# A change to a kernel

A Trainium2 kernel in Tile. Each change is traced through the code before it is run; then its result is given, and at the end why.

## The inputs

From the reference program:

~~~python
D_MODEL = 1024
BATCH = 1
SEQ = 512
DEPTH = 2
HEAD_DIM = 64
A_HEADS = 4
DILATED_PATTERNS = ((128, 1), (512, 4), (2048, 16))
WIN_BLOCK = 64
B_HEADS = 8
MLA_Q_LORA = 384
MLA_KV_LORA = 256
MLA_NOPE = 64
MLA_ROPE = 32
MLA_V = 64
ROPE_THETA = 10000.0
C_HEADS = 4
DIFF_QK = 32
DIFF_V = 64
D_FF = 2816
QUERY_BLOCK = 128
EPS = 1e-6
NEG_INF = -1e30
A_COLS = 3 * A_HEADS * HEAD_DIM
B_COLS = MLA_Q_LORA + MLA_KV_LORA + MLA_ROPE
C_COLS = 2 * (C_HEADS * 2 * DIFF_QK) + C_HEADS * DIFF_V
N_IN = A_COLS + B_COLS + C_COLS
D_MIX = A_HEADS * HEAD_DIM + B_HEADS * MLA_V + C_HEADS * DIFF_V
kernel_name = "hybrid_dilated_mla_diff_macaron_encoder"
_drawn_inputs = setup_inputs
def setup_inputs(seed: int = 0) -> dict:
    key = jax.random.key(seed)
    ks = iter(jax.random.split(key, 32))
    f32 = jnp.float32
    def dense(shape, fan_in):
        return jax.random.normal(next(ks), shape, f32) * (fan_in ** -0.5)
    def gain(shape):
        return 1.0 + 0.02 * jax.random.normal(next(ks), shape, f32)
    return {
        "x": jax.random.normal(next(ks), (BATCH, SEQ, D_MODEL), f32),
        "positions": jnp.broadcast_to(jnp.arange(SEQ, dtype=jnp.int32), (BATCH, SEQ)),
        "ffn1_norm": gain((DEPTH, D_MODEL)),
        "ffn1_w_gate": dense((DEPTH, D_MODEL, D_FF), D_MODEL),
        "ffn1_w_up": dense((DEPTH, D_MODEL, D_FF), D_MODEL),
        "ffn1_w_down": dense((DEPTH, D_FF, D_MODEL), D_FF),
        "mix_norm": gain((DEPTH, D_MODEL)),
        "w_in": dense((DEPTH, D_MODEL, N_IN), D_MODEL),
        "mla_q_norm": gain((DEPTH, MLA_Q_LORA)),
        "mla_w_uq": dense((DEPTH, MLA_Q_LORA, B_HEADS * (MLA_NOPE + MLA_ROPE)), MLA_Q_LORA),
        "mla_kv_norm": gain((DEPTH, MLA_KV_LORA)),
        "mla_w_ukv": dense((DEPTH, MLA_KV_LORA, B_HEADS * (MLA_NOPE + MLA_V)), MLA_KV_LORA),
        "diff_lambda_q1": 0.1 * jax.random.normal(next(ks), (DEPTH, DIFF_QK), f32),
        "diff_lambda_k1": 0.1 * jax.random.normal(next(ks), (DEPTH, DIFF_QK), f32),
        "diff_lambda_q2": 0.1 * jax.random.normal(next(ks), (DEPTH, DIFF_QK), f32),
        "diff_lambda_k2": 0.1 * jax.random.normal(next(ks), (DEPTH, DIFF_QK), f32),
        "diff_head_norm": gain((DEPTH, DIFF_V)),
        "w_out": dense((DEPTH, D_MIX, D_MODEL), D_MIX),
        "ffn2_norm": gain((DEPTH, D_MODEL)),
        "ffn2_w_gate": dense((DEPTH, D_MODEL, D_FF), D_MODEL),
        "ffn2_w_up": dense((DEPTH, D_MODEL, D_FF), D_MODEL),
        "ffn2_w_down": dense((DEPTH, D_FF, D_MODEL), D_FF),
        "final_norm": gain((D_MODEL,)),
    }
def setup_inputs(seed=0):
    import zlib
    import numpy as np
    out = dict(_drawn_inputs(seed))
    spreads = {}
    factors = {'ffn1_norm': 4.17,
     'mix_norm': 2.944,
     'mla_q_norm': 8.0,
     'mla_kv_norm': 8.0,
     'diff_lambda_k2': 4.032,
     'diff_head_norm': 5.375,
     'ffn2_norm': 5.408,
     'final_norm': 2.741}
    for name, (base, spread) in spreads.items():
        noise = np.random.default_rng([zlib.crc32(name.encode()), seed]).standard_normal(out[name].shape)
        drawn = base * np.exp(spread * noise) if base else spread * noise
        out[name] = __import__('jax').numpy.asarray(drawn.astype(out[name].dtype))
    for name, factor in factors.items():
        out[name] = (out[name] * factor).astype(out[name].dtype)
    return out
~~~

## The kernel

This version passes the check below.

~~~python
import math
from contextlib import ExitStack
from functools import partial
import numpy as np
import concourse.bass as bass
import concourse.tile as tile
from concourse import mybir
F32 = mybir.dt.float32
F32R = mybir.dt.float32r
I32 = mybir.dt.int32
AF = mybir.ActivationFunctionType
ALU = mybir.AluOpType
AX = mybir.AxisListType
P = 128
D = 1024
S = 512
DEPTH = 2
DFF = 2816
KD = D // P
QC = S // P
NJ = DFF // P
HJ = NJ // 2
EPS = 1e-6
A_SLOPE = [2.0 ** -(2 * i + 1) for i in range(4)]
C_SLOPE = [2.0 ** -(2 * i + 2) for i in range(4)]
BIG = 3.0e38
G_F1, G_MIX, G_F2, G_FIN, G_Q, G_KV, G_DH = 0, 16, 32, 48, 56, 62, 66
NG = 68
C_ID, C_BONES, C_ONES, C_INV, C_SGN, C_CSC, C_ASC = 0, 128, 256, 384, 385, 386, 388
NCONST = 390
class Kern:
    def __init__(self, ctx, tc, io, out):
        self.tc = tc
        self.nc = tc.nc
        self.io = io
        self.out = out
        pool = lambda name, bufs, **kw: ctx.enter_context(tc.tile_pool(name=name, bufs=bufs, **kw))
        self.keep = pool("keep", 1)
        self.slots = pool("slots", 44)
        self.big = pool("big", 7)
        self.wraw = pool("wraw", 3)
        self.whi = pool("whi", 3)
        self.wlo = pool("wlo", 3)
        self.small = pool("small", 12)
        self.dram = pool("dram", 1, space=bass.MemoryType.DRAM)
        self.psum = pool("psum", 8, space=bass.MemoryType.PSUM)
        self.n = 0
        self.nd, self.ba = [], [[] for _ in range(4)]
    def name(self, s):
        self.n += 1
        return f"{s}_{self.n}"
    def slot(self, s, dt=F32, parts=P):
        return self.slots.tile([parts, S], dt, tag="s", name=self.name(s))
    def pair(self, s):
        return self.slot(s + "h", F32R), self.slot(s + "l", F32R)
    def bigt(self, s, shape, dt=F32):
        return self.big.tile(shape, dt, tag="b", name=self.name(s))
    def ps(self, s):
        return self.psum.tile([P, S], F32, tag="ps", name=self.name(s))
    def col(self, s, n=1):
        return self.small.tile([P, n], F32, tag=f"c{n}", name=self.name(s))
    def stream(self, blocks):
        self.blocks = blocks
        self.loaded = {}
        self.halves = {}
        self.nload = self.nsplit = self.nget = 0
        self.advance()
    def advance(self):
        nc = self.nc
        while self.nload < len(self.blocks) and self.nload < self.nget + 3:
            src = self.blocks[self.nload]
            t = self.wraw.tile(list(src.shape), F32, tag="w", name=self.name("wr"))
            nc.sync.dma_start(t, src)
            self.loaded[self.nload] = t
            self.nload += 1
        while self.nsplit < self.nload and self.nsplit < self.nget + 2:
            t = self.loaded.pop(self.nsplit)
            hi = self.whi.tile(list(t.shape), F32R, tag="w", name=self.name("wh"))
            lo = self.wlo.tile(list(t.shape), F32R, tag="w", name=self.name("wl"))
            nc.scalar.copy(hi, t)
            nc.vector.tensor_tensor(lo, t, hi.bitcast(F32), ALU.subtract)
            self.halves[self.nsplit] = (hi, lo)
            self.nsplit += 1
    def weight(self):
        self.advance()
        w = self.halves.pop(self.nget)
        self.nget += 1
        return w
    def mm3(self, ps, a, b, first, last):
        mm = self.nc.tensor.matmul
        mm(ps, a[0], b[0], start=first, stop=False)
        mm(ps, a[0], b[1], start=False, stop=False)
        mm(ps, a[1], b[0], start=False, stop=last)
    def split(self, src, s, scale=None):
        hi, lo = self.pair(s)
        nc = self.nc
        if scale is None:
            nc.scalar.copy(hi, src)
            nc.vector.tensor_tensor(lo, src, hi.bitcast(F32), ALU.subtract)
        else:
            nc.scalar.activation(hi, src, AF.Copy, scale=scale)
            nc.vector.scalar_tensor_tensor(lo, src, scale, hi.bitcast(F32), ALU.mult, ALU.subtract)
        return hi, lo
    class Norm:
        pass
    def norm_chunk(self, nm, src, gain):
        nc = self.nc
        if gain is not None:
            nm.xg.append(self.split(src, "xg", gain))
        sq = self.slot("sq")
        nc.scalar.activation(sq, src, AF.Square)
        if nm.acc is None:
            nm.acc = sq
        else:
            nc.gpsimd.tensor_tensor(nm.acc, nm.acc, sq, ALU.add)
    def new_norm(self):
        nm = Kern.Norm()
        nm.xg, nm.acc, nm.r = [], None, None
        return nm
    def rstd(self, acc, ones, dim, keep=None):
        nc = self.nc
        s = self.split(acc, "ss")
        ps = self.ps("ssq")
        nc.tensor.matmul(ps, ones, s[0], start=True, stop=False)
        nc.tensor.matmul(ps, ones, s[1], start=False, stop=True)
        v = self.slot("var")
        nc.vector.tensor_scalar(v, ps, 1.0 / dim, EPS, ALU.mult, ALU.add)
        y = self.slot("y")
        nc.scalar.activation(y, v, AF.Ln)
        nc.scalar.activation(y, y, AF.Exp, scale=-0.5)
        t = self.slot("nt")
        nc.vector.tensor_tensor(t, y, y, ALU.mult)
        nc.vector.tensor_tensor(t, t, v, ALU.mult)
        nc.vector.tensor_scalar(t, t, -0.5, 1.5, ALU.mult, ALU.add)
        r = self.slot("r")
        nc.vector.tensor_tensor(r, t, y, ALU.mult)
        return r
    def rcol(self, r):
        nc = self.nc
        ps = self.ps("rc")
        for t in range(QC):
            nc.tensor.transpose(ps[:, t * P:(t + 1) * P], r[:, t * P:(t + 1) * P], self.ident)
        c = self.col("rcol", 4)
        nc.vector.tensor_copy(c, ps.rearrange("p (t c) -> p t c", t=QC)[:, :, 0])
        return c
    def setup(self):
        nc, io, keep = self.nc, self.io, self.keep
        self.x = []
        self.gains = keep.tile([P, NG], F32, name="gains")
        nc.scalar.dma_start(self.gains, io["gains"])
        for k in range(KD):
            t = keep.tile([P, S], F32, name=f"x{k}")
            nc.scalar.dma_start(t, io["xT"][:, k, :])
            self.x.append(t)
        cst = keep.tile([P, NCONST], F32, name="cst")
        nc.scalar.dma_start(cst, io["consts"])
        self.ident = cst[:, C_ID:C_ID + P]
        self.cst = cst
        rep = keep.tile([P, 256], F32R, name="rep")
        nc.vector.tensor_copy(rep, cst[:, C_BONES:C_BONES + 256])
        self.bones = rep[:, 0:P]
        self.ones = rep[:, P:2 * P]
    def setup_angles(self):
        nc, io, keep = self.nc, self.io, self.keep
        cst = self.cst
        self.posr = keep.tile([P, S], I32, name="posr")
        nc.sync.dma_start(self.posr, io["pos"].partition_broadcast(P))
        self.posc = keep.tile([P, QC], I32, name="posc")
        nc.sync.dma_start(self.posc, io["posc"])
        ang = self.slot("ang")
        nc.vector.tensor_copy(ang, self.posr)
        nc.vector.tensor_scalar(ang, ang, cst[:, C_INV:C_INV + 1], None, ALU.mult)
        kk = self.slot("kk")
        magic = 1.5 * 2.0 ** 23
        nc.vector.tensor_scalar(kk, ang, 1.0 / (2 * math.pi), magic, ALU.mult, ALU.add)
        nc.vector.tensor_scalar(kk, kk, magic, None, ALU.subtract)
        c1 = 6.28125
        c2 = float(np.float32(np.floor((2 * math.pi - c1) * 2.0 ** 21) / 2.0 ** 21))
        c3 = 2 * math.pi - c1 - c2
        for c in (c1, c2, c3):
            nc.vector.scalar_tensor_tensor(ang, kk, -c, ang, ALU.mult, ALU.add)
        lim = 3.1415925
        nc.vector.tensor_scalar(ang, ang, lim, -lim, ALU.min, ALU.max)
        self.sinT = keep.tile([P, S], F32, name="sinT")
        self.cosT = keep.tile([P, S], F32, name="cosT")
        nc.scalar.activation(self.sinT, ang, AF.Sin)
        nc.vector.tensor_scalar(self.sinT, self.sinT, cst[:, C_SGN:C_SGN + 1], None, ALU.mult)
        nc.scalar.activation(kk, ang, AF.Sin, scale=0.5)
        nc.vector.tensor_tensor(kk, kk, kk, ALU.mult)
        nc.vector.tensor_scalar(self.cosT, kk, -2.0, 1.0, ALU.mult, ALU.add)
    def setup_bias(self, q):
        nc = self.nc
        d, f, nd = self.slot("di", I32), self.slot("df"), self.slot("nd")
        nc.gpsimd.tensor_tensor(d, self.posr, self.posc[:, q:q + 1].broadcast_to([P, S]), ALU.subtract)
        nc.vector.tensor_copy(f, d)
        nc.vector.scalar_tensor_tensor(nd, f, -1.0, f, ALU.mult, ALU.min)
        t = self.dram.tile([P, S], F32, name=f"nd{q}")
        nc.gpsimd.dma_start(t, nd)
        self.nd.append(t)
        for h in range(4):
            b = self.slot("bi")
            nc.gpsimd.dma_start(b, self.io["lncm"][h, :, q, :])
            nc.gpsimd.tensor_tensor(b, b, nd, ALU.add)
            t = self.dram.tile([P, S], F32, name=f"ba{h}_{q}")
            nc.gpsimd.dma_start(t, b)
            self.ba[h].append(t)
    def ffn_blocks(self, l, f):
        out = []
        for h in range(2):
            for j in range(HJ):
                for g in range(2):
                    out.append(self.io["wgu"][l, f, h * HJ + j, :, g])
            for m in range(KD):
                out.append(self.io["wdn"][l, f, h, m, :, 0:6])
                out.append(self.io["wdn"][l, f, h, m, :, 6:11])
        return out
    def ffn(self, nm, done, tasks=()):
        nc = self.nc
        r = rh = None
        tasks = list(tasks)
        for half in range(2):
            hh = [self.bigt("hh", [P, 4, S], F32R) for _ in range(3)]
            hl = [self.bigt("hl", [P, 4, S], F32R) for _ in range(3)]
            for j in range(HJ):
                pss = []
                for g in range(2):
                    w = self.weight()
                    ps = self.ps("gu")
                    for k in range(KD):
                        self.mm3(ps, (w[0][:, k, :], w[1][:, k, :]), nm.xg[k], k == 0, k == KD - 1)
                    pss.append(ps)
                    if r is None:
                        nc.scalar.preload_act_table_set("natural_log_exp_and_others")
                        r = self.rstd(nm.acc, self.ones, D)
                        rh = self.slot("rh")
                        nc.vector.tensor_scalar(rh, r, 0.5, None, ALU.mult)
                if tasks and j % 2:
                    tasks.pop(0)()
                t1 = self.slot("t1")
                nc.vector.tensor_tensor(t1, pss[0], r, ALU.mult)
                nc.scalar.activation(t1, t1, AF.Silu)
                nc.vector.tensor_tensor(t1, pss[1], t1, ALU.mult)
                a, b = j // 4, j % 4
                nc.scalar.copy(hh[a][:, b, :], t1)
                nc.vector.tensor_tensor(hl[a][:, b, :], t1, hh[a][:, b, :].bitcast(F32), ALU.subtract)
            if half == 1:
                nm.xg = None
            for m in range(KD):
                ps = self.ps("dn")
                for c in range(2):
                    w = self.weight()
                    for i in range(6 - c):
                        k = 6 * c + i
                        a, b = k // 4, k % 4
                        self.mm3(ps, (w[0][:, i, :], w[1][:, i, :]), (hh[a][:, b, :], hl[a][:, b, :]),
                                 k == 0, k == HJ - 1)
                t = self.slot("dt")
                nc.vector.tensor_tensor(t, ps, rh, ALU.mult)
                nc.vector.tensor_tensor(self.x[m], self.x[m], t, ALU.add)
                if half == 1:
                    done(m)
    def scores(self, q, k, rows, qc):
        ps = self.ps("sc")
        c = slice(qc * P, (qc + 1) * P)
        self.mm3(ps, (q[0][rows, c], q[1][rows, c]), (k[0][rows, :], k[1][rows, :]), True, True)
        return ps
    def biased_max(self, ps, bias, scale):
        p, nm = self.slot("p"), self.col("nm")
        self.nc.vector.tensor_tensor_reduce(p, ps, bias, -scale, BIG, ALU.add, ALU.min, accum_out=nm)
        return p, p, nm, -1.0
    def plain_max(self, ps):
        nm = self.col("nm")
        self.nc.vector.tensor_reduce(nm, ps, AX.X, ALU.max, negate=True)
        return None, ps, nm, 1.0
    def exp(self, e):
        p, src, nm, scale = e
        if p is None:
            p = self.slot("p")
        s = self.col("s")
        self.nc.scalar.activation(p, src, AF.Exp, bias=nm, scale=scale, accum_out=s)
        return p, s
    def new_pt(self):
        return (self.bigt("pth", [P, QC, S], F32R), self.bigt("ptl", [P, QC, S], F32R))
    def turn(self, u, pt):
        nc = self.nc
        ps = self.ps("tr")
        for k in range(QC):
            c = slice(k * P, (k + 1) * P)
            nc.tensor.transpose(ps[:, c], u["p"][:, c], self.ident)
        c = slice(u["qc"] * P, (u["qc"] + 1) * P)
        u["t"] = (pt[0][:, :, c], pt[1][:, :, c], ps.rearrange("p (k c) -> p k c", k=QC))
    def turned_hi(self, u):
        hi, lo, src = u["t"]
        self.nc.scalar.copy(hi, src)
    def turned_lo(self, u):
        hi, lo, src = u["t"]
        self.nc.vector.tensor_tensor(lo, src, hi.bitcast(F32), ALU.subtract)
    def weigh(self, v, par, pt, o, odd):
        nc = self.nc
        ps = self.ps("av")
        c = slice(odd * P, (odd + 1) * P)
        for k in range(QC):
            nc.tensor.matmul(ps, v[:, par, k, c], pt[0][:, k, :], start=(k == 0), stop=False)
            nc.tensor.matmul(ps, v[:, par, k, c], pt[1][:, k, :], start=False, stop=(k == QC - 1))
        mine, other = (slice(64, 128), slice(0, 64)) if odd else (slice(0, 64), slice(64, 128))
        nc.scalar.copy(o[mine, :], ps[other, :])
        nc.vector.tensor_tensor(o[mine, :], ps[mine, :], o[mine, :], ALU.add)
    def put_v(self, v, par0, npar, kc, ps, rc):
        nc = self.nc
        src = ps.rearrange("p (a e c) -> p a e c", e=2, c=64)
        dst = v[:, par0:par0 + npar, kc, :].rearrange("p a (f c) -> p a f c", f=4)
        hi = dst[:, :, 0:4:3, :]
        lo = dst[:, :, 1:3, :]
        nc.scalar.activation(hi, src, AF.Copy, scale=rc)
        for e in range(2):
            nc.vector.scalar_tensor_tensor(lo[:, :, e, :], src[:, :, e, :], rc, hi[:, :, e, :].bitcast(F32),
                                           ALU.mult, ALU.subtract)
    def mix_blocks(self, l):
        io = self.io
        out = [io["wf"][l, t] for t in range(4)]
        out += [io["wv"][l, :, 2 * i:2 * i + 2] for i in range(4)]
        out += [io["wf"][l, t] for t in range(4, 13)]
        out += [io["wkpe"][l]]
        out += [io["wkvv"][l]]
        out += [io["wuq"][l, :, 4:6], io["wkvn"][l], io["wuq"][l, :, 0:2], io["wuq"][l, :, 2:4]]
        out += [io["wo"][l, m] for m in range(KD)]
        return out
    def project(self, nm, r, scale=None):
        nc = self.nc
        w = self.weight()
        ps = self.ps("pj")
        for k in range(KD):
            self.mm3(ps, (w[0][:, k, :], w[1][:, k, :]), nm.xg[k], k == 0, k == KD - 1)
        if nm.r is None:
            nm.r = self.rstd(nm.acc, self.ones, D)
            nm.rc = self.rcol(nm.r)
        t = self.slot("pt")
        nc.vector.tensor_tensor(t, ps, nm.r, ALU.mult)
        return t
    def rope(self, t, n, s):
        nc = self.nc
        sh = self.slot("rsh")
        nc.vector.stream_shuffle(sh[0:n], t[0:n], list(range(16, 32)) + list(range(16)))
        o = self.slot(s)
        nc.gpsimd.tensor_tensor(sh[0:n], sh[0:n], self.sinT[0:n], ALU.mult)
        nc.gpsimd.tensor_tensor(t[0:n], t[0:n], self.cosT[0:n], ALU.mult)
        nc.gpsimd.tensor_tensor(o[0:n], t[0:n], sh[0:n], ALU.add)
        hi, lo = self.pair(s)
        nc.scalar.copy(hi[0:n], o[0:n])
        nc.vector.tensor_tensor(lo[0:n], o[0:n], hi[0:n].bitcast(F32), ALU.subtract)
        return hi, lo
    def mix(self, l, nm, done):
        nc, io = self.nc, self.io
        g = self.gains
        lam_init = 0.8 - 0.6 * math.exp(-0.3 * l)
        nc.scalar.preload_act_table_set("natural_log_exp_and_others")
        lv = self.slot("lv")
        nc.scalar.dma_start(lv[:, 0:128], io["lams"][l:l + 1, :].partition_broadcast(P))
        e = self.col("le", 2)
        lam = self.col("lam", 2)
        junk = self.slot("junk")
        for i in range(2):
            nc.vector.tensor_tensor_reduce(junk[:, 0:32], lv[:, 64 * i:64 * i + 32], lv[:, 64 * i + 32:64 * i + 64],
                                           1.0, 0.0, ALU.mult, ALU.add, accum_out=e[:, i:i + 1])
        nc.scalar.activation(e, e, AF.Exp)
        nc.vector.tensor_tensor(lam[:, 0:1], e[:, 1:2], e[:, 0:1], ALU.subtract)
        nc.vector.tensor_scalar(lam[:, 0:1], lam[:, 0:1], lam_init, None, ALU.subtract)
        nc.vector.tensor_scalar(lam[:, 1:2], g[:, G_DH + l:G_DH + l + 1], 1.0 - lam_init, None, ALU.mult)
        nlam, gdh = lam[:, 0:1], lam[:, 1:2]
        aq, ak = [], []
        for t in range(2):
            aq.append(self.split(self.project(nm, None), "aq", self.cst[:, C_ASC + t:C_ASC + t + 1]))
        for t in range(2):
            ak.append(self.split(self.project(nm, None), "ak"))
        va = self.bigt("va", [P, 2, QC, 256], F32R)
        vc = self.bigt("vc", [P, 2, QC, 256], F32R)
        pv = [self.ps("pv") for _ in range(QC)]
        for i in range(4):
            w = self.weight()
            for t in range(QC):
                c = slice(t * P, (t + 1) * P)
                for kk in range(2):
                    k = 2 * i + kk
                    self.mm3(pv[t], (nm.xg[k][0][:, c], nm.xg[k][1][:, c]), (w[0][:, kk, :], w[1][:, kk, :]),
                             k == 0, k == KD - 1)
        for t in range(QC):
            self.put_v(va, 0, 2, t, pv[t][:, 0:256], nm.rc[:, t:t + 1])
            self.put_v(vc, 0, 2, t, pv[t][:, 256:512], nm.rc[:, t:t + 1])
        nq, nkv = self.new_norm(), self.new_norm()
        for t in range(3):
            self.norm_chunk(nq, self.project(nm, None), g[:, G_Q + 3 * l + t:G_Q + 3 * l + t + 1])
        for t in range(2):
            self.norm_chunk(nkv, self.project(nm, None), g[:, G_KV + 2 * l + t:G_KV + 2 * l + t + 1])
        cq, ck = [], []
        for t in range(2):
            cq.append(self.split(self.project(nm, None), "cq", self.cst[:, C_CSC + t:C_CSC + t + 1]))
        for t in range(2):
            ck.append(self.split(self.project(nm, None), "ck"))
        w = self.weight()
        ps = self.ps("kpe")
        for k in range(KD):
            self.mm3(ps[0:32], (w[0][:, k, :], w[1][:, k, :]), nm.xg[k], k == 0, k == KD - 1)
        kt = self.slot("kt")
        nc.vector.tensor_tensor(kt[0:32], ps[0:32], nm.r[0:32], ALU.mult)
        krot = self.rope(kt, 32, "krot")
        nm.xg = nm.r = nm.acc = None
        mixed = {}
        units, prep = [], {}
        outs = {}
        def middle(u):
            rs = []
            for p, s in u["e"]:
                ri = self.col("ri")
                nc.vector.reciprocal(ri, s)
                rs.append(ri)
            p = u["p"] = u["e"][0][0]
            if len(rs) == 2:
                nc.vector.tensor_tensor(rs[1], rs[1], nlam, ALU.mult)
            for (q, s), ri in zip(u["e"], rs):
                nc.gpsimd.tensor_scalar(q, q, ri, 1.0, ALU.mult, ALU.mult)
            if len(rs) == 2:
                nc.gpsimd.tensor_tensor(p, p, u["e"][1][0], ALU.add)
        def head_a(h):
            pr, odd = divmod(h, 2)
            rows = slice(64 * odd, 64 * odd + 64)
            st = {}
            def load(u):
                u["b"] = self.slot("bias")
                nc.sync.dma_start(u["b"], self.ba[h][u["qc"]])
            def front(u):
                u["e"] = [self.biased_max(self.scores(aq[pr], ak[pr], rows, u["qc"]), u["b"], A_SLOPE[h])]
            def post():
                if not odd:
                    outs["a", pr] = self.slot("oa")
                o = outs["a", pr]
                self.weigh(va, pr, st["pt"], o, odd)
                if odd:
                    mixed[pr] = self.split(o, "ma")
            return st, load, front, post
        def head_c(h):
            pr, odd = divmod(h, 2)
            st = {}
            def load(u):
                u["b"] = self.slot("bias")
                nc.sync.dma_start(u["b"], self.nd[u["qc"]])
            def front(u):
                u["e"] = []
                for c in range(2):
                    rows = slice(64 * odd + 32 * c, 64 * odd + 32 * c + 32)
                    u["e"].append(self.biased_max(self.scores(cq[pr], ck[pr], rows, u["qc"]), u["b"], C_SLOPE[h]))
            def post():
                if not odd:
                    outs["c", pr] = self.slot("oc")
                o = outs["c", pr]
                self.weigh(vc, pr, st["pt"], o, odd)
                if odd:
                    sq = self.slot("sq")
                    nc.scalar.activation(sq, o, AF.Square)
                    r = self.rstd(sq, self.bones, 64)
                    nc.vector.scalar_tensor_tensor(o, o, gdh, r, ALU.mult, ALU.mult)
                    mixed[6 + pr] = self.split(o, "mc")
            return st, load, front, post
        bt = {}
        def prep_norm():
            bt["rq"] = self.rstd(nq.acc, self.ones, 384)
            nc.vector.tensor_scalar(bt["rq"], bt["rq"], 96 ** -0.5, None, ALU.mult)
            bt["rkv"] = self.rstd(nkv.acc, self.ones, 256)
            bt["rkc"] = self.rcol(bt["rkv"])
        def prep_v(t):
            if t == 0:
                bt["wv"] = self.weight()
                bt["vb"] = [self.bigt("vb", [P, 2, QC, 256], F32R) for _ in range(2)]
            w = bt["wv"]
            c = slice(t * P, (t + 1) * P)
            ps = self.ps("pv")
            for k in range(2):
                self.mm3(ps, (nkv.xg[k][0][:, c], nkv.xg[k][1][:, c]), (w[0][:, k, :], w[1][:, k, :]), k == 0, k == 1)
            for i in range(2):
                self.put_v(bt["vb"][i], 0, 2, t, ps[:, 256 * i:256 * i + 256], bt["rkc"][:, t:t + 1])
        def prep_rope(t):
            if t == 0:
                bt["wr"] = self.weight()
                bt["qrot"] = []
            w = bt["wr"]
            ps = self.ps("qr")
            for k in range(3):
                self.mm3(ps, (w[0][:, t, k, :], w[1][:, t, k, :]), nq.xg[k], k == 0, k == 2)
            qt = self.slot("qt")
            nc.vector.tensor_tensor(qt, ps, bt["rq"], ALU.mult)
            bt["qrot"].append(self.rope(qt, P, "qrot"))
        def prep_pair(pr):
            if pr == 0:
                bt["wk"] = self.weight()
            if pr % 2 == 0:
                bt["wq"] = self.weight()
            wk, wq, qrot = bt["wk"], bt["wq"], bt["qrot"]
            ps = self.ps("qn")
            for k in range(3):
                self.mm3(ps, (wq[0][:, pr % 2, k, :], wq[1][:, pr % 2, k, :]), nq.xg[k], k == 0, k == 2)
            qe = self.slot("qe")
            nc.vector.tensor_tensor(qe, ps, bt["rq"], ALU.mult)
            qe = self.split(qe, "qe")
            ps = self.ps("kn")
            for k in range(2):
                self.mm3(ps, (wk[0][:, pr, k, :], wk[1][:, pr, k, :]), nkv.xg[k], k == 0, k == 1)
            ke = self.slot("ke")
            nc.vector.tensor_tensor(ke, ps, bt["rkv"], ALU.mult)
            ke = self.split(ke, "ke")
            qo, ko = self.pair("qo"), self.pair("ko")
            for i in range(2):
                b = 64 * (pr % 2)
                for dst, src in ((qo[i][0:64], qe[i][64:128]), (ko[i][0:64], ke[i][64:128]),
                                 (qe[i][64:96], qrot[pr // 2][i][b:b + 32]),
                                 (qo[i][64:96], qrot[pr // 2][i][b + 32:b + 64]),
                                 (ke[i][64:96], krot[i][0:32]), (ko[i][64:96], krot[i][0:32])):
                    nc.sync.dma_start(dst.bitcast(F32), src.bitcast(F32))
            bt["qk", 2 * pr], bt["qk", 2 * pr + 1] = (qe, ke), (qo, ko)
        def head_b(h):
            pr, odd = divmod(h, 2)
            st = {}
            def front(u):
                q, k = bt["qk", h]
                u["e"] = [self.plain_max(self.scores(q, k, slice(0, 96), u["qc"]))]
            def post():
                if not odd:
                    outs["b", pr] = self.slot("ob")
                o = outs["b", pr]
                self.weigh(bt["vb"][pr // 2], pr % 2, st["pt"], o, odd)
                if odd:
                    mixed[2 + pr] = self.split(o, "mb")
            return st, None, front, post
        units = []
        for hd in [head_a(h) for h in range(4)] + [head_c(h) for h in range(4)] + [head_b(h) for h in range(8)]:
            for qc in range(QC):
                units.append({"qc": qc, "head": hd})
        prep = {15: [prep_norm], 22: [partial(prep_rope, 0)], 23: [partial(prep_rope, 1)]}
        for t in range(4):
            prep[17 + t] = [partial(prep_v, t)]
        for pr in range(4):
            prep.setdefault(26 + 8 * pr, []).append(partial(prep_pair, pr))
        n = len(units)
        at = lambda j: units[j] if 0 <= j < n else None
        for i in range(-6, n + 3):
            for f in prep.get(i, ()):
                f()
            u = at(i + 5)
            if u and u["head"][1]:
                u["head"][1](u)
            u = at(i + 1)
            if u:
                middle(u)
            u = at(i + 2)
            if u:
                u["e"] = [self.exp(e) for e in u["e"]]
            u = at(i)
            if u:
                st = u["head"][0]
                if u["qc"] == 0:
                    st["pt"] = self.new_pt()
                self.turn(u, st["pt"])
                self.turned_hi(u)
            u = at(i - 1)
            if u:
                self.turned_lo(u)
            u = at(i + 3)
            if u:
                u["head"][2](u)
            u = at(i - 2)
            if u and u["qc"] == QC - 1:
                u["head"][3]()
        order = [0, 1, 6, 7, 2, 3, 4, 5]
        for m in range(KD):
            w = self.weight()
            ps = self.ps("po")
            for i, k in enumerate(order):
                self.mm3(ps, (w[0][:, k, :], w[1][:, k, :]), mixed[k], i == 0, i == KD - 1)
            nc.vector.tensor_tensor(self.x[m], self.x[m], ps, ALU.add)
            done(m)
    def run(self):
        nc, g = self.nc, self.gains_cols
        blocks = []
        for l in range(DEPTH):
            blocks += self.ffn_blocks(l, 0) + self.mix_blocks(l) + self.ffn_blocks(l, 1)
        self.setup()
        self.stream(blocks)
        nm = self.new_norm()
        for k in range(KD):
            self.norm_chunk(nm, self.x[k], g(G_F1, k))
        def follow(base):
            nxt = self.new_norm()
            return nxt, (lambda m: self.norm_chunk(nxt, self.x[m], None if base is None else g(base, m)))
        for l in range(DEPTH):
            nxt, done = follow(G_MIX + 8 * l)
            tasks = [self.setup_angles] + [partial(self.setup_bias, q) for q in range(QC)] if l == 0 else []
            self.ffn(nm, done, tasks)
            nm = nxt
            nxt, done = follow(G_F2 + 8 * l)
            self.mix(l, nm, done)
            nm = nxt
            nxt, done = follow(G_F1 + 8 * (l + 1) if l + 1 < DEPTH else None)
            self.ffn(nm, done)
            nm = nxt
        r = self.rstd(nm.acc, self.ones, D)
        for k in range(KD):
            o = self.slot("out")
            nc.vector.scalar_tensor_tensor(o, self.x[k], g(G_FIN, k), r, ALU.mult, ALU.mult)
            nc.sync.dma_start(self.out[:, k, :], o)
    def gains_cols(self, base, k):
        return self.gains[:, base + k:base + k + 1]
def emit(tc, io, out):
    with ExitStack() as ctx, tc.manual_schedule():
        Kern(ctx, tc, io, out).run()
def host_layout(inp):
    f = {k: np.asarray(v) for k, v in inp.items()}
    ca = np.ascontiguousarray
    a = {}
    a["xT"] = ca(f["x"][0].T.reshape(KD, P, S).transpose(1, 0, 2))
    pos = f["positions"].astype(np.int32, copy=False)
    a["pos"] = ca(pos.reshape(1, S))
    a["posc"] = ca(pos.reshape(QC, P).T)
    def gu(w):
        return w.reshape(DEPTH, KD, P, NJ, P).transpose(0, 3, 2, 1, 4)
    a["wgu"] = ca(np.stack([np.stack([gu(f[n + "_w_gate"]), gu(f[n + "_w_up"])], axis=3)
                            for n in ("ffn1", "ffn2")], axis=1))
    a["wdn"] = ca(np.stack([f[n + "_w_down"].reshape(DEPTH, 2, HJ, P, KD, P).transpose(0, 1, 4, 3, 2, 5)
                            for n in ("ffn1", "ffn2")], axis=1))
    w = f["w_in"].reshape(DEPTH, KD, P, -1).transpose(0, 2, 1, 3)
    feats = [0, 128, 256, 384] + [768 + P * i for i in range(5)] + [1440 + P * i for i in range(4)]
    a["wf"] = ca(np.stack([w[..., c:c + P] for c in feats], axis=1))
    a["wkpe"] = ca(w[..., 1408:1440])
    a["wv"] = ca(np.concatenate([w[..., 512:768], w[..., 1952:2208]], axis=-1))
    uq = f["mla_w_uq"].reshape(DEPTH, 3, P, 8, 96)
    nope = uq[..., :64].reshape(DEPTH, 3, P, 4, P)
    rope = uq[..., 64:].reshape(DEPTH, 3, P, 2, P)
    a["wuq"] = ca(np.concatenate([nope, rope], axis=3).transpose(0, 2, 3, 1, 4))
    ukv = f["mla_w_ukv"].reshape(DEPTH, 2, P, 8, 128)
    a["wkvn"] = ca(ukv[..., :64].reshape(DEPTH, 2, P, 4, P).transpose(0, 2, 3, 1, 4))
    a["wkvv"] = ca(ukv[..., 64:].reshape(DEPTH, 2, P, 512).transpose(0, 2, 1, 3))
    a["wo"] = ca(f["w_out"].reshape(DEPTH, KD, P, KD, P).transpose(0, 3, 2, 1, 4))
    def cols(v):
        return v.reshape(-1, P).T
    dh = f["diff_head_norm"]
    a["gains"] = ca(np.concatenate([
        cols(f["ffn1_norm"]), cols(f["mix_norm"]), cols(f["ffn2_norm"]), cols(f["final_norm"]),
        cols(f["mla_q_norm"]), cols(f["mla_kv_norm"]), np.concatenate([dh, dh], axis=1).T], axis=1))
    a["lams"] = ca(np.concatenate([f["diff_lambda_q1"], f["diff_lambda_k1"],
                                   f["diff_lambda_q2"], f["diff_lambda_k2"]], axis=1))
    c = np.zeros((P, NCONST), np.float32)
    p = np.arange(P)
    c[:, C_ID:C_ID + P] = np.eye(P)
    c[:, C_BONES:C_BONES + P] = (p[:, None] // 64) == (p[None, :] // 64)
    c[:, C_ONES:C_ONES + P] = 1.0
    inv = np.float32(10000.0) ** (-np.arange(16, dtype=np.float32) / np.float32(16))
    c[:, C_INV] = inv[p % 16]
    c[:, C_SGN] = np.where(p % 32 < 16, -1.0, 1.0)
    for t in range(2):
        c[:, C_CSC + t] = [32 ** -0.5 / C_SLOPE[2 * t + i // 64] for i in range(P)]
        c[:, C_ASC + t] = [0.125 / A_SLOPE[2 * t + i // 64] for i in range(P)]
    a["consts"] = c
    d = np.abs(np.arange(S)[:, None] - np.arange(S)[None, :])
    n = (d <= 64) * 1 + ((d % 4 == 0) & (d <= 256)) * 1 + (d % 16 == 0) * 1
    ln = np.where(n > 0, np.log(np.maximum(n, 1)), -1e30).astype(np.float32)
    ln = ln.reshape(QC, P, S).transpose(1, 0, 2)
    a["lncm"] = np.stack([ln * np.float32(1.0 / s) for s in A_SLOPE])
    return a
def kernel(**inputs):
    import concourse.bacc as _bacc
    from concourse.bass_utils import run_bass_kernel_spmd as _run
    nc = _bacc.Bacc("TRN2", target_bir_lowering=False, num_devices=1)
    arrays, io = {}, {}
    for name, a in host_layout(inputs).items():
        arrays[f"in_{name}_dram"] = a
        io[name] = nc.dram_tensor(f"in_{name}_dram", a.shape, mybir.dt.from_np(a.dtype), kind="ExternalInput").ap()
    out = nc.dram_tensor("out_0_dram", (P, KD, S), F32, kind="ExternalOutput").ap()
    with tile.TileContext(nc) as tc:
        emit(tc, io, out)
    r = _run(nc, [arrays], core_ids=[0])
    y = r.results[0]["out_0_dram"]
    return np.ascontiguousarray(y.transpose(1, 0, 2).reshape(1, D, S).transpose(0, 2, 1))
~~~

## The check

Each version is built for the chip and then run in the instruction-level simulator with its race detector on. The run must end, and the outputs must be finite and agree with the reference within bounds. A version can fail by a data race, a semaphore race, a deadlock, NaN or inf, wrong values, a read of memory that it has not written, or a refusal by the build. The simulator fills memory that was never written with NaN and refuses most reads of bytes that still belong to an earlier tile. Tile gives a tile its slot at its first write; tiles of one tag take their slots in the order in which the code first writes them, while other ready work may be reordered; a deadlock over slots is found when the kernel is built.

## Change 1, to the kernel above

~~~diff
--- before.py
+++ after.py
@@ -1,6 +1,5 @@
 import math
 from contextlib import ExitStack
-from functools import partial
 import numpy as np
 import concourse.bass as bass
 import concourse.tile as tile
@@ -28,6 +27,12 @@
 NG = 68
 C_ID, C_BONES, C_ONES, C_INV, C_SGN, C_CSC, C_ASC = 0, 128, 256, 384, 385, 386, 388
 NCONST = 390
+def finish(steps):
+    while True:
+        try:
+            next(steps)
+        except StopIteration as e:
+            return e.value
 class Kern:
     def __init__(self, ctx, tc, io, out):
         self.tc = tc
@@ -36,11 +41,11 @@
         self.out = out
         pool = lambda name, bufs, **kw: ctx.enter_context(tc.tile_pool(name=name, bufs=bufs, **kw))
         self.keep = pool("keep", 1)
-        self.slots = pool("slots", 44)
+        self.slots = pool("slots", 48)
         self.big = pool("big", 7)
         self.wraw = pool("wraw", 3)
-        self.whi = pool("whi", 3)
-        self.wlo = pool("wlo", 3)
+        self.whi = pool("whi", 2)
+        self.wlo = pool("wlo", 2)
         self.small = pool("small", 12)
         self.dram = pool("dram", 1, space=bass.MemoryType.DRAM)
         self.psum = pool("psum", 8, space=bass.MemoryType.PSUM)
@@ -117,17 +122,24 @@
         nm = Kern.Norm()
         nm.xg, nm.acc, nm.r = [], None, None
         return nm
-    def rstd(self, acc, ones, dim, keep=None):
-        nc = self.nc
-        s = self.split(acc, "ss")
+    def rstd_steps(self, acc, ones, dim):
+        nc = self.nc
+        hi, lo = self.pair("ss")
+        nc.scalar.copy(hi, acc)
+        yield
+        nc.vector.tensor_tensor(lo, acc, hi.bitcast(F32), ALU.subtract)
+        yield
         ps = self.ps("ssq")
-        nc.tensor.matmul(ps, ones, s[0], start=True, stop=False)
-        nc.tensor.matmul(ps, ones, s[1], start=False, stop=True)
+        nc.tensor.matmul(ps, ones, hi, start=True, stop=False)
+        nc.tensor.matmul(ps, ones, lo, start=False, stop=True)
+        yield
         v = self.slot("var")
         nc.vector.tensor_scalar(v, ps, 1.0 / dim, EPS, ALU.mult, ALU.add)
+        yield
         y = self.slot("y")
         nc.scalar.activation(y, v, AF.Ln)
         nc.scalar.activation(y, y, AF.Exp, scale=-0.5)
+        yield
         t = self.slot("nt")
         nc.vector.tensor_tensor(t, y, y, ALU.mult)
         nc.vector.tensor_tensor(t, t, v, ALU.mult)
@@ -135,6 +147,14 @@
         r = self.slot("r")
         nc.vector.tensor_tensor(r, t, y, ALU.mult)
         return r
+    def rstd(self, acc, ones, dim):
+        return finish(self.rstd_steps(acc, ones, dim))
+    def split_steps(self, src, s):
+        hi, lo = self.pair(s)
+        self.nc.scalar.copy(hi, src)
+        yield
+        self.nc.vector.tensor_tensor(lo, src, hi.bitcast(F32), ALU.subtract)
+        return hi, lo
     def rcol(self, r):
         nc = self.nc
         ps = self.ps("rc")
@@ -192,18 +212,26 @@
         nc = self.nc
         d, f, nd = self.slot("di", I32), self.slot("df"), self.slot("nd")
         nc.gpsimd.tensor_tensor(d, self.posr, self.posc[:, q:q + 1].broadcast_to([P, S]), ALU.subtract)
+        yield
         nc.vector.tensor_copy(f, d)
         nc.vector.scalar_tensor_tensor(nd, f, -1.0, f, ALU.mult, ALU.min)
+        yield
         t = self.dram.tile([P, S], F32, name=f"nd{q}")
         nc.gpsimd.dma_start(t, nd)
         self.nd.append(t)
         for h in range(4):
             b = self.slot("bi")
             nc.gpsimd.dma_start(b, self.io["lncm"][h, :, q, :])
+            yield
             nc.gpsimd.tensor_tensor(b, b, nd, ALU.add)
             t = self.dram.tile([P, S], F32, name=f"ba{h}_{q}")
             nc.gpsimd.dma_start(t, b)
             self.ba[h].append(t)
+    def setup_all(self):
+        self.setup_angles()
+        for q in range(QC):
+            yield
+            yield from self.setup_bias(q)
     def ffn_blocks(self, l, f):
         out = []
         for h in range(2):
@@ -214,10 +242,9 @@
                 out.append(self.io["wdn"][l, f, h, m, :, 0:6])
                 out.append(self.io["wdn"][l, f, h, m, :, 6:11])
         return out
-    def ffn(self, nm, done, tasks=()):
+    def ffn(self, nm, done, task=None):
         nc = self.nc
         r = rh = None
-        tasks = list(tasks)
         for half in range(2):
             hh = [self.bigt("hh", [P, 4, S], F32R) for _ in range(3)]
             hl = [self.bigt("hl", [P, 4, S], F32R) for _ in range(3)]
@@ -234,8 +261,8 @@
                         r = self.rstd(nm.acc, self.ones, D)
                         rh = self.slot("rh")
                         nc.vector.tensor_scalar(rh, r, 0.5, None, ALU.mult)
-                if tasks and j % 2:
-                    tasks.pop(0)()
+                if task and half + j > 1 and next(task, 1):
+                    task = None
                 t1 = self.slot("t1")
                 nc.vector.tensor_tensor(t1, pss[0], r, ALU.mult)
                 nc.scalar.activation(t1, t1, AF.Silu)
@@ -246,6 +273,8 @@
             if half == 1:
                 nm.xg = None
             for m in range(KD):
+                if task and next(task, 1):
+                    task = None
                 ps = self.ps("dn")
                 for c in range(2):
                     w = self.weight()
@@ -302,16 +331,20 @@
         for k in range(QC):
             nc.tensor.matmul(ps, v[:, par, k, c], pt[0][:, k, :], start=(k == 0), stop=False)
             nc.tensor.matmul(ps, v[:, par, k, c], pt[1][:, k, :], start=False, stop=(k == QC - 1))
+        yield
         mine, other = (slice(64, 128), slice(0, 64)) if odd else (slice(0, 64), slice(64, 128))
         nc.scalar.copy(o[mine, :], ps[other, :])
+        yield
         nc.vector.tensor_tensor(o[mine, :], ps[mine, :], o[mine, :], ALU.add)
-    def put_v(self, v, par0, npar, kc, ps, rc):
+        yield
+    def put_v(self, v, kc, ps, rc):
         nc = self.nc
         src = ps.rearrange("p (a e c) -> p a e c", e=2, c=64)
-        dst = v[:, par0:par0 + npar, kc, :].rearrange("p a (f c) -> p a f c", f=4)
+        dst = v[:, :, kc, :].rearrange("p a (f c) -> p a f c", f=4)
         hi = dst[:, :, 0:4:3, :]
         lo = dst[:, :, 1:3, :]
         nc.scalar.activation(hi, src, AF.Copy, scale=rc)
+        yield
         for e in range(2):
             nc.vector.scalar_tensor_tensor(lo[:, :, e, :], src[:, :, e, :], rc, hi[:, :, e, :].bitcast(F32),
                                            ALU.mult, ALU.subtract)
@@ -337,17 +370,19 @@
         t = self.slot("pt")
         nc.vector.tensor_tensor(t, ps, nm.r, ALU.mult)
         return t
-    def rope(self, t, n, s):
+    def rope_steps(self, t, n, s):
         nc = self.nc
         sh = self.slot("rsh")
         nc.vector.stream_shuffle(sh[0:n], t[0:n], list(range(16, 32)) + list(range(16)))
-        o = self.slot(s)
+        yield
         nc.gpsimd.tensor_tensor(sh[0:n], sh[0:n], self.sinT[0:n], ALU.mult)
         nc.gpsimd.tensor_tensor(t[0:n], t[0:n], self.cosT[0:n], ALU.mult)
-        nc.gpsimd.tensor_tensor(o[0:n], t[0:n], sh[0:n], ALU.add)
+        nc.gpsimd.tensor_tensor(t[0:n], t[0:n], sh[0:n], ALU.add)
+        yield
         hi, lo = self.pair(s)
-        nc.scalar.copy(hi[0:n], o[0:n])
-        nc.vector.tensor_tensor(lo[0:n], o[0:n], hi[0:n].bitcast(F32), ALU.subtract)
+        nc.scalar.copy(hi[0:n], t[0:n])
+        yield
+        nc.vector.tensor_tensor(lo[0:n], t[0:n], hi[0:n].bitcast(F32), ALU.subtract)
         return hi, lo
     def mix(self, l, nm, done):
         nc, io = self.nc, self.io
@@ -384,8 +419,8 @@
                     self.mm3(pv[t], (nm.xg[k][0][:, c], nm.xg[k][1][:, c]), (w[0][:, kk, :], w[1][:, kk, :]),
                              k == 0, k == KD - 1)
         for t in range(QC):
-            self.put_v(va, 0, 2, t, pv[t][:, 0:256], nm.rc[:, t:t + 1])
-            self.put_v(vc, 0, 2, t, pv[t][:, 256:512], nm.rc[:, t:t + 1])
+            finish(self.put_v(va, t, pv[t][:, 0:256], nm.rc[:, t:t + 1]))
+            finish(self.put_v(vc, t, pv[t][:, 256:512], nm.rc[:, t:t + 1]))
         nq, nkv = self.new_norm(), self.new_norm()
         for t in range(3):
             self.norm_chunk(nq, self.project(nm, None), g[:, G_Q + 3 * l + t:G_Q + 3 * l + t + 1])
@@ -402,10 +437,9 @@
             self.mm3(ps[0:32], (w[0][:, k, :], w[1][:, k, :]), nm.xg[k], k == 0, k == KD - 1)
         kt = self.slot("kt")
         nc.vector.tensor_tensor(kt[0:32], ps[0:32], nm.r[0:32], ALU.mult)
-        krot = self.rope(kt, 32, "krot")
+        krot = finish(self.rope_steps(kt, 32, "krot"))
         nm.xg = nm.r = nm.acc = None
         mixed = {}
-        units, prep = [], {}
         outs = {}
         def middle(u):
             rs = []
@@ -433,9 +467,9 @@
                 if not odd:
                     outs["a", pr] = self.slot("oa")
                 o = outs["a", pr]
-                self.weigh(va, pr, st["pt"], o, odd)
+                yield from self.weigh(va, pr, st["pt"], o, odd)
                 if odd:
-                    mixed[pr] = self.split(o, "ma")
+                    mixed[pr] = yield from self.split_steps(o, "ma")
             return st, load, front, post
         def head_c(h):
             pr, odd = divmod(h, 2)
@@ -452,20 +486,24 @@
                 if not odd:
                     outs["c", pr] = self.slot("oc")
                 o = outs["c", pr]
-                self.weigh(vc, pr, st["pt"], o, odd)
+                yield from self.weigh(vc, pr, st["pt"], o, odd)
                 if odd:
                     sq = self.slot("sq")
                     nc.scalar.activation(sq, o, AF.Square)
-                    r = self.rstd(sq, self.bones, 64)
+                    r = yield from self.rstd_steps(sq, self.bones, 64)
                     nc.vector.scalar_tensor_tensor(o, o, gdh, r, ALU.mult, ALU.mult)
-                    mixed[6 + pr] = self.split(o, "mc")
+                    yield
+                    mixed[6 + pr] = yield from self.split_steps(o, "mc")
             return st, load, front, post
         bt = {}
-        def prep_norm():
-            bt["rq"] = self.rstd(nq.acc, self.ones, 384)
-            nc.vector.tensor_scalar(bt["rq"], bt["rq"], 96 ** -0.5, None, ALU.mult)
-            bt["rkv"] = self.rstd(nkv.acc, self.ones, 256)
-            bt["rkc"] = self.rcol(bt["rkv"])
+        def prep_q():
+            r = yield from self.rstd_steps(nq.acc, self.ones, 384)
+            nc.vector.tensor_scalar(r, r, 96 ** -0.5, None, ALU.mult)
+            bt["rq"] = r
+        def prep_kv():
+            r = bt["rkv"] = yield from self.rstd_steps(nkv.acc, self.ones, 256)
+            yield
+            bt["rkc"] = self.rcol(r)
         def prep_v(t):
             if t == 0:
                 bt["wv"] = self.weight()
@@ -475,8 +513,9 @@
             ps = self.ps("pv")
             for k in range(2):
                 self.mm3(ps, (nkv.xg[k][0][:, c], nkv.xg[k][1][:, c]), (w[0][:, k, :], w[1][:, k, :]), k == 0, k == 1)
+            yield
             for i in range(2):
-                self.put_v(bt["vb"][i], 0, 2, t, ps[:, 256 * i:256 * i + 256], bt["rkc"][:, t:t + 1])
+                yield from self.put_v(bt["vb"][i], t, ps[:, 256 * i:256 * i + 256], bt["rkc"][:, t:t + 1])
         def prep_rope(t):
             if t == 0:
                 bt["wr"] = self.weight()
@@ -485,9 +524,10 @@
             ps = self.ps("qr")
             for k in range(3):
                 self.mm3(ps, (w[0][:, t, k, :], w[1][:, t, k, :]), nq.xg[k], k == 0, k == 2)
+            yield
             qt = self.slot("qt")
             nc.vector.tensor_tensor(qt, ps, bt["rq"], ALU.mult)
-            bt["qrot"].append(self.rope(qt, P, "qrot"))
+            bt["qrot"].append((yield from self.rope_steps(qt, P, "qrot")))
         def prep_pair(pr):
             if pr == 0:
                 bt["wk"] = self.weight()
@@ -497,15 +537,17 @@
             ps = self.ps("qn")
             for k in range(3):
                 self.mm3(ps, (wq[0][:, pr % 2, k, :], wq[1][:, pr % 2, k, :]), nq.xg[k], k == 0, k == 2)
+            yield
             qe = self.slot("qe")
             nc.vector.tensor_tensor(qe, ps, bt["rq"], ALU.mult)
-            qe = self.split(qe, "qe")
             ps = self.ps("kn")
             for k in range(2):
                 self.mm3(ps, (wk[0][:, pr, k, :], wk[1][:, pr, k, :]), nkv.xg[k], k == 0, k == 1)
+            yield
             ke = self.slot("ke")
             nc.vector.tensor_tensor(ke, ps, bt["rkv"], ALU.mult)
-            ke = self.split(ke, "ke")
+            qe = yield from self.split_steps(qe, "qe")
+            ke = yield from self.split_steps(ke, "ke")
             qo, ko = self.pair("qo"), self.pair("ko")
             for i in range(2):
                 b = 64 * (pr % 2)
@@ -525,24 +567,23 @@
                 if not odd:
                     outs["b", pr] = self.slot("ob")
                 o = outs["b", pr]
-                self.weigh(bt["vb"][pr // 2], pr % 2, st["pt"], o, odd)
+                yield from self.weigh(bt["vb"][pr // 2], pr % 2, st["pt"], o, odd)
                 if odd:
-                    mixed[2 + pr] = self.split(o, "mb")
+                    mixed[2 + pr] = yield from self.split_steps(o, "mb")
             return st, None, front, post
         units = []
         for hd in [head_a(h) for h in range(4)] + [head_c(h) for h in range(4)] + [head_b(h) for h in range(8)]:
             for qc in range(QC):
                 units.append({"qc": qc, "head": hd})
-        prep = {15: [prep_norm], 22: [partial(prep_rope, 0)], 23: [partial(prep_rope, 1)]}
+        starts = {0: [prep_kv()], 1: [prep_q()], 17: [prep_rope(0)], 19: [prep_rope(1)]}
         for t in range(4):
-            prep[17 + t] = [partial(prep_v, t)]
+            starts.setdefault(16 + 2 * t, []).insert(0, prep_v(t))
         for pr in range(4):
-            prep.setdefault(26 + 8 * pr, []).append(partial(prep_pair, pr))
+            starts.setdefault(24 + 8 * pr, []).append(prep_pair(pr))
+        running = []
         n = len(units)
         at = lambda j: units[j] if 0 <= j < n else None
         for i in range(-6, n + 3):
-            for f in prep.get(i, ()):
-                f()
             u = at(i + 5)
             if u and u["head"][1]:
                 u["head"][1](u)
@@ -567,7 +608,13 @@
                 u["head"][2](u)
             u = at(i - 2)
             if u and u["qc"] == QC - 1:
-                u["head"][3]()
+                running.append(u["head"][3]())
+            running += starts.get(i, ())
+            for g in list(running):
+                if next(g, 1):
+                    running.remove(g)
+        for g in running:
+            finish(g)
         order = [0, 1, 6, 7, 2, 3, 4, 5]
         for m in range(KD):
             w = self.weight()
@@ -591,8 +638,7 @@
             return nxt, (lambda m: self.norm_chunk(nxt, self.x[m], None if base is None else g(base, m)))
         for l in range(DEPTH):
             nxt, done = follow(G_MIX + 8 * l)
-            tasks = [self.setup_angles] + [partial(self.setup_bias, q) for q in range(QC)] if l == 0 else []
-            self.ffn(nm, done, tasks)
+            self.ffn(nm, done, self.setup_all() if l == 0 else None)
             nm = nxt
             nxt, done = follow(G_F2 + 8 * l)
             self.mix(l, nm, done)
~~~

### Trace

1. The hunks, in order.
 - `partial` is dropped and `finish` added, which drains a generator.
 - Pools: `slots` goes 44 to 48 (2 KiB each); `whi` and `wlo` go 3 to 2.
 - `rstd`, `split`, `weigh`, `put_v`, `rope` and `setup_bias` become generators. `rope` now writes its result into `t`, not a new `o`.
 - `ffn` takes one generator `task` and steps it per `j` and per `m`.
 - `prep_norm` splits into `prep_q` and `prep_kv`, starting at i=1 and i=0. `prep_v` starts at 16, 18, 20, 22, `prep_rope` at 17 and 19, `prep_pair` at 24, 32, 40, 48.
 - The unit loop appends each `post()` to `running` and steps every generator once per trip, at the end of the trip.

2. Space. A weight tile is at most [128, 8, 128] fp32, 4096 bytes per partition (`wgu`, `wo`, `wv`, `wf`). Four added slots cost 4 × 2048 = 8192 bytes. One tile less in each of `whi` and `wlo` returns 2 × 4096 = 8192 bytes. The total does not change.

3. Generator protocol. A bare `yield` makes `next(g, 1)` return None, which is false, so the generator stays. Exhaustion returns 1, so it is removed. The loop walks `list(running)`, so removal is safe. The name `g` in `for g in list(running)` overwrites the gains inside `mix`; but `gdh` and the norm gains are taken earlier, and no closure in `mix` reads `g`. No fault there.

4. Is the `ffn` task exhausted? Per `q`, `setup_all` yields once and `setup_bias` yields 2 + 4 times, 7 in all, so 28 yields. Steps available: 9 (j=2..10) + 8 + 10 (j=1..10 in half 1) + 8 = 35. All the `nd` and `ba` tiles are made before `mix`.

5. Are the names set before they are read? `prep_kv` starts at i=0, passes five yields in `rstd_steps` plus one, and sets `rkc` at i=6; `prep_v` uses it at 17. `prep_rope(1)` starts at 19, yields four times and appends at 23. `prep_pair(0)` runs 24 to 28 and sets `bt["qk", 0]` at 28; unit 32's `front` is at i=29. Pair 3 ends at 52 and unit 56's `front` is at 53. Each is set in time.

6. Does `big` (7) hold? At 16 there are `va`, `vc` and two pairs of `pt` (heads 3 and 4), which is 6. `vb[0]` is first written by `put_v` at 17, the seventh. `vb[1]` is first written at 18, after head 3's `weigh` matmuls, emitted at 17, have finished with `va` and that head's pair. That fits.

7. Weight halves in the steady case. `weight()` calls `advance()` with `nget` = g, which splits while `self.nsplit < self.nget + 2`, so blocks g and g+1 exist on return. With two slots, block g+1 takes the place of g-1. In `ffn`, `project` and `wo`, every matmul on g-1 has already been emitted when `weight()` is called for g. Two slots suffice there.

8. Weight halves that are held. Name the `mix` tail blocks: W0 = `wkvv`, W1 = `wuq[4:6]`, W2 = `wkvn`, W3 = `wuq[0:2]`, W4 = `wuq[2:4]`, W5 = first `wo`.
 - i=16, `prep_v(0)`: `bt["wv"] = self.weight()` takes W0 and splits W1. W0 is read again at 18, 20 and 22.
 - i=17, `prep_rope(0)`: `bt["wr"] = self.weight()` has `nget` at W1, so `advance` splits W2, emitting `nc.scalar.copy(hi, t)` and the `lo` subtraction before the rope matmuls. W1 is read again at 19 by `prep_rope(1)`.
 So W2's first write needs a third slot while W0 (until 22) and W1 (until 19) are live.

9. Did the old kernel meet this? There `prep_v` ended at 20 and rope began at 22, so W0 was finished. At `prep_pair(0)` W2, W3 and W4 were live together: exactly three slots. At `prep_pair(2)` W2, W4 and W5 were live, again three, W3 being released. The old count of 3 was needed.

10. Can the wait at i=17 be satisfied? The nearest release is W1's, after the matmuls of `prep_rope(1)` emitted at 19.
 - `emit` runs under `tc.manual_schedule()`, so engine order is taken here as the code's order; the body of that call is not printed.
 - The Trainium skill's PSUM page states that the ScalarE and VectorE queues are strict FIFO, and that TensorE matmuls start and complete in program order.
 - ScalarE stops at W2's `hi` copy. VectorE stops at the `lo` subtraction, which reads that `hi`.
 - At i=18, `middle` for unit 19 needs `nc.vector.reciprocal(ri, s)`, behind the stopped subtraction. Its gpsimd scaling of `q` then never runs.
 - At i=19, `self.turn` for unit 19 transposes that `u["p"]` on TensorE. It precedes `prep_rope(1)`'s matmuls, because the running generators come last in the trip.
 So W1's release waits on the transpose, which waits on the reciprocal, which waits on W2's `lo`, which waits on W1's release. The cycle closes.

11. Could reordering rescue it? If the scheduler let later exps, reciprocals and transposes pass the W2 split, W1 would be released and the cycle would open. Tiles of one tag keep their order, but other ready work may move, so this remains a doubt.

12. The same fault comes back later. `prep_pair(0)` at 24 calls `weight()` twice, the second call splitting W4 while W2 (read until pair 3 at 48) and W3 (read until pair 1 at 32) are both live. The release comes eight units later and sits behind many exps and reciprocals. At `prep_pair(2)`, W5 must wait on W2 or W4, both read until 48.

13. Other new accesses. In-place `rope` writes `t` on gpsimd after `sh` is multiplied, and its `hi`/`lo` are read from `t` by other engines under Tile's tracking. `split_steps` uses the same operands as `split`. No rule is broken.

14. Weighing. Names, counts of steps, `big` and SBUF space all hold. The reduced `whi`/`wlo` count does not cover the blocks kept in `bt` across trips. In code order this gives a slot cycle at i=17 of the first `mix`, which would be found while the kernel is being built, before any value is computed. The forecast is a deadlock; only free reordering past the blocked copy would avoid it.

Verdict before the run: it deadlocks (chance of passing: 7 in 100).

### Result

The version deadlocked.

~~~text
DeadlockException: Deadlock detected!
Tile wh_770_3985 (needed by I-3987, InstTensorCopy from kernel.py::85) is waiting for a slot of tag 'w' of pool 'whi' (bufs=2); all of that tag's slots are held by wh_557_3352, wh_751_3925.
If the tiles on a line above must be live at the same time, raise bufs= for their tag or give some of them another tag.
  line 721, in kernel: with tile.TileContext(nc) as tc:
~~~

## Trying a fix

Step 8 found this: `wh_770_3985` is likely W2, refused because likely W0 (`wh_557_3352`) and W1 (`wh_751_3925`) hold both `whi` slots (`bufs=2`). Step 12's later holds also need three. `wlo` mirrors this, so both return to 3; step 2's bytes come from `slots`.

~~~diff
--- before.py
+++ after.py
@@ -42,9 +42,9 @@
         pool = lambda name, bufs, **kw: ctx.enter_context(tc.tile_pool(name=name, bufs=bufs, **kw))
         self.keep = pool("keep", 1)
-        self.slots = pool("slots", 48)
+        self.slots = pool("slots", 44)
         self.big = pool("big", 7)
         self.wraw = pool("wraw", 3)
-        self.whi = pool("whi", 2)
-        self.wlo = pool("wlo", 2)
+        self.whi = pool("whi", 3)
+        self.wlo = pool("wlo", 3)
         self.small = pool("small", 12)
         self.dram = pool("dram", 1, space=bass.MemoryType.DRAM)
~~~

Three halves cover W0-W2 at i=17, W2-W4 at 24 and W2, W4, W5 at 40; the generators stay. Space equals the passing kernel's. The risk is 44 `slots` under longer lifetimes: the unit loop counts at most about 42 live in code order, because each pair's `q` and `k` end before the next pair's `qo` and `ko`. The 46 wanted around `ck` are unchanged, and the `kpe` matmuls release `nm.xg` there. A miscount in either could deadlock. Chance of passing: 88 in 100.

The patched version passed the check.

The run confirms that three `whi` and `wlo` slots with 44 `slots` pass; the patched version was not run on a chip. It cures the fault for the check and keeps the generators, but gives up the four added `slots` and the two saved weight buffers. No run tested `wlo` at 3 or `slots` at 44 alone, nor counted the peak of "about 42". Part of the space could come from `wraw` instead, untried.

## Why change 1 failed

The rule, as the message states it: a tile waits while every slot of its tag is held. The wait becomes a deadlock here because the release needs work queued behind the blocked split, taking engine order as code order. Before the change, three slots and rope starting at i=22, after `prep_v` had ended at i=20, protected these lines.

On a chip. The build stops while the instructions are being ordered, so no program exists and nothing reaches a chip.

The trace in hindsight. Step 8 decided it by counting the third live block, and step 10 closed the cycle.

Step 1 is false where "`rstd`, `split`" are said to "become generators": both stay plain functions, with `rstd_steps` and `split_steps` added beside them. Step 12 is false in a number: "W2 (read until pair 3 at 48)" should be 49, because `prep_pair(3)` yields after the `qn` matmuls and reads `wk` for `kn` one trip later. "Both read until 48" holds for W4 alone.

Step 10 rested on the unprinted body of `tc.manual_schedule()`; the deadlock shows that no reordering of the kind in step 11 rescued the build. The failing build did not show step 12's later stalls apart from the first; the patched version's third slot covers them by count.

To carry over. When a change lowers `bufs` of a pool with lookahead or interleaves its readers, count the tiles kept across trips plus the prefetched one at each `weight()` call, and check which instructions queued behind the blocked split its release depends on.
